# A change to a kernel

A Trainium2 kernel in raw Bass. Each change is traced through the code before it is run; then its result is given, and at the end why.

## The inputs

From the reference program:

~~~python
D_MODEL = 1024
BATCH = 1
SEQ = 1024
DEPTH = 1
DEC_BATCH = 8
DEC_SEQ = 4
PAST_LEN = 2048
PAGE_SIZE = 128
N_HEADS = 8
QK_NOPE = 64
QK_ROPE = 32
V_HEAD = 64
Q_RANK = 384
KV_RANK = 256
CONV_CH = 512
CONV_WIDTH = 31
D_ATT = N_HEADS * V_HEAD
D_MIX = D_ATT + CONV_CH
D_IN = Q_RANK + KV_RANK + QK_ROPE + 2 * CONV_CH
D_FF = 2816
PLE_DIM = 256
ROPE_BASE = 10000.0
EPS = 1e-6
Q_BLOCK = 128
SCALE = (QK_NOPE + QK_ROPE) ** -0.5
NEG_INF = -1e30
kernel_name = 'hymba_mla_conformer_macaron_ple_step'
~~~

The reference program's inputs, by name, type and shape:

~~~text
x_prompt: float32 [1, 1024, 1024]
x_sample: float32 [8, 4, 1024]
cache_ckv: float32 [1, 160, 128, 256]
cache_kpe: float32 [1, 160, 128, 32]
state_conv: float32 [1, 8, 30, 512]
page_table: int32 [8, 16]
p_prompt: float32 [1, 1, 1024, 256]
p_sample: float32 [1, 8, 4, 256]
g_ff1: float32 [1, 1024]
w1_gate: float32 [1, 1024, 2816]
w1_up: float32 [1, 1024, 2816]
w1_down: float32 [1, 2816, 1024]
g_mix: float32 [1, 1024]
w_in: float32 [1, 1024, 1696]
g_q: float32 [1, 384]
w_q_up: float32 [1, 384, 8, 96]
g_kv: float32 [1, 256]
w_uk: float32 [1, 256, 8, 64]
w_uv: float32 [1, 256, 8, 64]
conv_w: float32 [1, 31, 512]
conv_b: float32 [1, 512]
g_cn: float32 [1, 512]
b_cn: float32 [1, 512]
w_o: float32 [1, 1024, 1024]
g_ff2: float32 [1, 1024]
w2_gate: float32 [1, 1024, 2816]
w2_up: float32 [1, 1024, 2816]
w2_down: float32 [1, 2816, 1024]
g_ple: float32 [1, 1024]
w_pg: float32 [1, 1024, 1024]
b_pg: float32 [1, 1024]
w_pp: float32 [1, 256, 1024]
g_final: float32 [1024]
~~~

## The kernel

This version passes the check below. Parts that the changes do not touch are left out, as marked.

~~~python
from collections import namedtuple
from contextlib import ExitStack
import concourse.bass as bass
from concourse import mybir
P = 128
D_MODEL, SEQ, DEC_B, DEC_T = 1024, 1024, 8, 4
ROWS = SEQ + DEC_B * DEC_T
NRB = 3
RB = ROWS // NRB
KC = D_MODEL // P
D_FF = 2816
GROUPS = D_FF // (2 * P)
# ... lines 13 to 27 left out
RING = 6
# ... lines 29 to 34 left out
N_ALL = N_PLE + len(PLE_ORDER)
KH = KC // 2
BLK = KH * P
# ... lines 38 to 44 stand in the diff
FF_PROD = 2 * PROD0 + 2 * PROD * (GROUPS - 1)
FF_READ = 12 * GROUPS
FF_TAKE = FF_SCALED = 6 * (GROUPS - 1)
FF_SUMS = 10 * (GROUPS - 1)
FF_BLOCKS = 8 + 20 * (GROUPS - 1) + 4
PHASES = 2 + 3 * (GROUPS - 1) + 1
G_FF1, G_MIX, G_FF2, G_PLE, G_FIN = (KC * i for i in range(5))
# ... lines 52 to 58 left out
N_GAINS = W_CONV + CC * TAPS
# ... lines 60 to 66 left out
DOWN = NRB * KC
# ... lines 68 to 74 left out
for after, item in (((1, 0), "n1"), ((0, 1), "n2"), ((1, 2), "l0"), ((4, 2), "l1")):
# ... lines 76 to 83 left out
Y_PLE = Y_FF2 + DOWN * GROUPS + NRB
# ... lines 85 to 89 left out
PPT = TOK // PAGE
LOADS = 4 * TILES
UNITS = 2 * QB * PAIRS
# ... lines 93 to 98 stand in the diff
def gate_at(f, i, g):
    if g == 0:
        return At(f, i, GROUPS * f, FF_PROD * f, FF_READ * f, 0, 0, FF_BLOCKS * f, 0, PHASES * f)
    e = g - 1
    return At(f, i, GROUPS * f + g, FF_PROD * f + 2 * PROD0 + 2 * PROD * e, FF_READ * f + 12 * g, FF_TAKE * f + 6 * e,
              FF_SUMS * f + 10 * e, FF_BLOCKS * f + 8 + 20 * e, (8 + 20 * e) % BLKS, PHASES * f + 2 + 3 * e)
# ... lines 105 to 141 left out
C_ORDER = [("S", g, c) if k == 0 else ("V", g, c) for g in range(2) for k in range(2) for c in range(TILES)]
GLU_TAPS = (0, 0, 0, 3, 4, 2, 0, 4, 4, 2, 2, 3)
TAPS_AT = 3 * (2, 2, 3, 3, 3, 4, 4, 7) + (2, 2, 3, 3, 3, 3, 0, 0)
class Tally:
    def __init__(self, eng, sem):
        self.eng, self.sem, self.n, self.off = eng, sem, 0, 0
    def hit(self, ins):
        ins.then_inc(self.sem, 1)
# ... lines 150 to 152 left out
def program(nc, wstream, ffw, pairw, wpe_d, wn_d, ukT_d, xT, hist, gains, trig, ident_d, tri_d, smask_d, cache,
# ... lines 154 to 162 left out
    ones = sb(ctx, "ones", [P, P])
    gain = sb(ctx, "gain", [P, N_GAINS])
# ... lines 165 to 199 left out
    n32 = sb(za, "n32", [P, KC, RB])
    sq = sb(za, "sq", [P, KC, RB])
    red = sb(za, "red", [P, RB])
    rstd = sb(za, "rstd", [P, NRB, RB])
# ... lines 204 to 243 left out
    n_hi = sb(zn, "n_hi", [P, KC, ROWS], f32r)
    zy = scope()
    y_mid = sb(zy, "y_rows", [P, KC, ROWS])[:, :, RB:2 * RB]
    zy.close()
    n_lo = sb(zn, "n_lo", [P, KC, ROWS], f32r)
# ... lines 249 to 251 left out
    bhi, blo, bsum = {}, {}, {}
    def weight_block(i):
        bhi[i] = sb(zf, f"bhi{i}", [P, BLK], f32r)
# ... lines 255 to 257 left out
        blo[i] = sb(zf, f"blo{i}", [P, BLK], f32r)
# ... lines 259 to 262 left out
    H = sb(zf, "H", [P, 2, ROWS], f32r)
# ... lines 264 to 266 left out
    L = sb(zf, "L", [P, 2, ROWS], f32r)
# ... lines 268 to 282 left out
    y_last = [t[:, 0:2 * RB].rearrange("p (c n) -> p c n", c=2) for t in (raw[0], raw[1], y4, y6)]
# ... lines 284 to 307 left out
    ps = ctx.enter_context(nc.psum_tensor("ps", [P, 8, 512], f32))
    psf = ps[:, :, :].rearrange("p b n -> p (b n)")
    def sem(name):
        return ctx.enter_context(nc.semaphore(name))
# ... lines 312 to 322 left out
    one_ready, one_free = sem("one_ready"), sem("one_free")
    act_gate, gated = sem("act_gate"), sem("gated")
    hid_high, hid_ready = sem("hid_high"), sem("hid_ready")
    b_made, t_made, x_hi, x_ready = sem("b_made"), sem("t_made"), sem("x_hi"), sem("x_ready")
    s_made, blk_hi, blk_ready, prod = sem("s_made"), sem("blk_hi"), sem("blk_ready"), sem("prod")
    act_read, dve_read = sem("act_read"), sem("dve_read")
    q_scaled, g_silu, g_final = sem("q_scaled"), sem("g_silu"), sem("g_final")
# ... lines 330 to 335 stand in the diff
    lat_sq, lat_red, lat_root, lat_norm = sem("lat_sq"), sem("lat_red"), sem("lat_root"), sem("lat_norm")
    trig_in, pw_in = sem("trig_in"), [sem("pw_in0"), sem("pw_in1")]
    kpe_ready = sem("kpe_ready")
# ... lines 339 to 349 left out
        sem(n) for n in ("ln_sum", "ln_cent", "ln_sq", "ln_root", "ln_recip", "ln_scaled", "ln_act", "ln_hi", "ln_lo"))
# ... lines 351 to 359 left out
    def rows(r):
        return slice(r * RB, (r + 1) * RB)
    def cell(t, x):
        return t[:, x[0], rows(x[1])]
    def bank(b):
        return ps[:, b, 0:RB]
    def load_tile(eng, n, pg):
        kind, g, c = C_ORDER[n]
        if n >= 2:
            before = C_ORDER[n - 2]
            if before[0] == "S":
                eng.wait_ge(b_ready, B_ORDER.index(before) + 1)
            else:
                eng.wait_ge(c_used, TILES * before[1] + before[2] + 1)
# ... lines 374 to 382 left out
    def _(sp):
# ... lines 384 to 466 left out
            half(1, 0, x)
        ffn_stream(1, N_PLE)
# ... lines 469 to 479 stand in the diff
        nc.gpsimd.memset(ones[:, :], 1.0).then_inc(ready0, 1)
        nc.gpsimd.memset(stat[:, 23:24], EPS).then_inc(ready0, 1)
        nc.gpsimd.memset(stat[:, 16:17], 0.0).then_inc(pair_free, 2)
        nc.gpsimd.memset(stat[:, 17:18], 0.0).then_inc(one_free, 4)
        for r in range(NRB):
            pool.wait_ge(n32_ready, r + 1)
            pool.dma_start(hsave[:, :, rows(r)], h[:, :, rows(r)]).then_inc(h_saved, 16)
        pool.wait_ge(n_ready, 2 * NRB * KC)
# ... lines 488 to 509 left out
        for r in range(NRB):
            pool.wait_ge(ln_cent, r + 1)
            nc.gpsimd.tensor_tensor(lnsq[:, r, :, :], cacc[:, :, rows(r)], cacc[:, :, rows(r)], ALU.mult)\
# ... lines 513 to 529 stand in the diff
    @block.tensor
    def _(pe):
        def split_product(out, w_h, w_l, x_h, x_l, first, last, onto=False):
            nc.tensor.matmul(out, w_l, x_h, start=first, stop=False, skip_group_check=onto)
            nc.tensor.matmul(out, w_h, x_l, start=False, stop=False, skip_group_check=onto)
            return nc.tensor.matmul(out, w_h, x_h, start=False, stop=last, skip_group_check=onto)
        def contract(out, ring, r, chunks=KC, src=(n_hi, n_lo), cols=0, part=None, norm=None):
            for c in part or range(chunks):
                if norm is not None:
                    pe.wait_ge(n_ready, KC * (NRB * norm + r) + c + 1)
                w = slice(cols + c * P, cols + (c + 1) * P)
                last = split_product(out, whi[ring][:, w], wlo[ring][:, w], src[0][:, c, rows(r)],
                                     src[1][:, c, rows(r)], c == 0, c == chunks - 1)
            return last
        def row_sum(y, wait_sem, wait_val, src):
            pe.wait_ge(wait_sem, wait_val)
            pe.wait_ge(one_free, y + 1)
            nc.tensor.matmul(ps[:, 4 + y % 4, 0:RB], ones[:, :], src, start=True, stop=True).then_inc(one_ready, 1)
        def norm_sum(norm, r, y):
            row_sum(y, sq_summed, NRB * norm + r + 1, red[:, :])
        def ffn(f, y0, norm):
            def product(out, w, x_h, x_l, first, last, onto=False):
                for c in range(KH):
                    ins = split_product(out, bhi[w][:, c * P:(c + 1) * P], blo[w][:, c * P:(c + 1) * P], x_h(c), x_l(c),
                                        first and c == 0, last and c == KH - 1, onto)
                ins.then_inc(prod, 1)
# ... lines 556 to 558 left out
            def summed(out, w, name, first):
                pe.wait_ge(x_ready, len(T_USED) * f + T_USED.index(name) + 1)
                product(out, w, lambda c: XH[name][:, c, :], lambda c: XL[name][:, c, :], first, True, not first)
            def plain_unit(a, y=None):
                for r in range(NRB):
                    for fi in range(2):
# ... lines 565 to 567 left out
                        else:
                            b = bank(4 + (y + j) % 4)
                            if j < 4:
                                pe.wait_ge(one_free, y + j + 1)
                        if j >= 4:
                            pe.wait_ge(dve_read, a.read + j - 3)
                        for x, k_half in ((0, 0), (1, 1)) if fi == 0 else ((2, 1), (3, 0)):
                            pe.wait_ge(blk_ready, a.m + x + 1)
                            w = (a.slot + x) % BLKS
                            for c in range(KH * k_half, KH * (k_half + 1)):
                                if y is None:
                                    pe.wait_ge(n_ready, KC * (NRB * norm + r) + c + 1)
                                ins = split_product(b, bhi[w][:, c % KH * P:(c % KH + 1) * P],
# ... lines 581 to 630 left out
            def down_part(o, r, k, y, slot):
                w = slice(o % 4 * P, (o % 4 + 1) * P)
                b = (slot + 2 * (o // 4) + k) % BLKS
                return split_product(bank(4 + y % 4), bhi[b][:, w], blo[b][:, w], H[:, k, rows(r)], L[:, k, rows(r)],
                                     k == 0, k == 1)
            def down(d, y):
                pe.wait_ge(hid_ready, count(d.i, 3, 3 * (d.g + 1)))
                for half in range(2):
                    pe.wait_ge(blk_ready, count(d.i, 20, d.m + 2 * half + 2))
                    for r in range(NRB):
                        for o in range(4 * half, 4 * half + 4):
                            pe.wait_ge(one_free, count(d.i, DOWN, y + 1))
                            down_part(o, r, 0, y, d.slot)
                            down_part(o, r, 1, y, d.slot).then_inc(one_ready, 1)
                            y += 1
# ... lines 646 to 661 stand in the diff
                unit(gate_at(f, i, 1))
                down(down_at(f, i, 0), y0)
                unit(up_at(f, i, 1), y0 + DOWN)
            down_last(down_at(f, None, GROUPS - 1), y0 + DOWN * (GROUPS - 1))
# ... lines 666 to 896 left out
        for i, tile in enumerate(WIN_ORDER[:-len(GLU_LAT)]):
            y = Y_WIN + i
            if tile in ("n1", "n2"):
                norm_sum(1, int(tile[1]), y)
                continue
            if tile[0] == "l":
                latent_sum(int(tile[1]))
# ... lines 904 to 912 stand in the diff
                t = T_WIN + x
                pe.wait_ge(w_split, N_WIN + 6 + 2 * c + 1 + 1)
                pe.wait_ge(pair_free, t + 1)
                b = 2 * (t % 2)
                contract(ps[:, b, 0:RB], (2 * c) % RING, r)
                contract(ps[:, b + 1, 0:RB], (2 * c + 1) % RING, r).then_inc(pair_ready, 1)
# ... lines 919 to 928 left out
        def wo_tile(i, part):
# ... lines 930 to 933 left out
            pe.wait_ge(one_free, y + 1)
            last = contract(ps[:, 4 + y % 4, 0:RB], (N_WO + o) % RING, r,
                            part={"attention": range(0, CC), "convolution": range(CC, KC), "all": None}[part])
            if part != "attention":
                last.then_inc(one_ready, 1)
# ... lines 939 to 946 left out
        for i, tile in enumerate(WO_ORDER):
            y = Y_WO + i
            if tile in ("sum0", "sum1"):
                norm_sum(2, int(tile[-1]), y)
                continue
            wo_tile(i, "convolution" if i < 4 else "all")
        ffn(1, Y_FF2, 2)
        for i, (o, r) in enumerate(PLE_TILES):
# ... lines 955 to 960 stand in the diff
            pe.wait_ge(w_split, N_PLE + PLE_ORDER.index(f"p{r}") + 1)
# ... lines 962 to 969 stand in the diff
    @block.scalar
    def _(act):
        def high(n, ring):
            act.wait_ge(raw_in[n % RAW], 16 * (n // RAW + 1))
            nc.scalar.activation(whi[ring][:, :], raw[n % RAW][:, :], ACT.Copy).then_inc(w_hi, 1)
        def squares(norm, r, sem_, val, src=h, dst=sq, ready=sq_ready, summed=sq_summed):
            act.wait_ge(sem_, val)
            kk = NRB * norm + r
            if kk:
                act.wait_ge(summed, kk)
            nc.scalar.activation(dst[:, :, :], src[:, :, rows(r)], ACT.Square).then_inc(ready, 1)
        def norm_high(r):
            act.wait_ge(n32_ready, r + 1)
            nc.scalar.activation(n_hi[:, :, rows(r)], n32[:, :, :], ACT.Copy).then_inc(n_high, KC)
        def gain_high(g0, r):
            for c in range(KC):
                nc.scalar.activation(n_hi[:, c, rows(r)], h[:, c, rows(r)], ACT.Copy,
                                     scale=gain[:, g0 + c:g0 + c + 1]).then_inc(n_high, 1)
        def norm_root(r, y):
            act.wait_ge(one_ready, y + 1)
            nc.scalar.activation(rstd[:, r, :], ps[:, 4 + y % 4, 0:RB], ACT.Sqrt, scale=1.0 / D_MODEL,
                                 bias=stat[:, 23:24]).then_inc(root, 1)
        def embed_high(r):
            n = N_PLE + PLE_ORDER.index(f"p{r}")
            act.wait_ge(raw_in[n % RAW], 16 * (n // RAW + 1))
            nc.scalar.activation(hid_hi[:, :, rows(r)], raw[n % RAW][:, 0:VC * RB].rearrange("p (c n) -> p c n", c=VC),
                                 ACT.Copy).then_inc(w_hi, 1)
# ... lines 997 to 1001 left out
        def operand_high(f, name):
            act.wait_ge(t_made, len(SUMMED) * f + SUMMED.index(name) + 1)
            nc.scalar.activation(XH[name][:, :, :], XF[name][:, :, :], ACT.Copy).then_inc(x_hi, 1)
        def consumed(a, n):
            act.wait_ge(prod, count(a.i, 22, a.prod + n))
        def raw_high(a, k, x=None):
            x = k if x is None else x
            act.wait_ge(half_in[x], count(a.i, 48, 16 * (a.phase + 1)))
            nc.scalar.activation(bhi[(a.slot + k) % BLKS][:, :], half_raw[x], ACT.Copy).then_inc(blk_hi, 1)
        def sum_high(a, k):
            act.wait_ge(s_made, count(a.i, 10, a.sums + {2: 3, 3: 4, 4: 5, 6: 3}[k]))
            w = (a.slot + k) % BLKS
            nc.scalar.activation(bhi[w][:, :], s4[:, :] if k == 6 else bsum[w][:, :], ACT.Copy).then_inc(blk_hi, 1)
        def take(a, n, b, t, x):
            consumed(a, n)
            nc.scalar.activation(cell(t, x), bank(b), ACT.Copy).then_inc(act_read, 1)
        def silu(a, x):
            if a.g % GROUPS == 0 and a.i is None:
                act.wait_ge(dve_read, a.read + x + 1)
                t = TILE0[x]
            else:
                if x in (0, 2, 3):
                    act.wait_ge(q_scaled, count(a.i, 3, a.take // 2 + {0: 1, 2: 2, 3: 3}[x]))
                else:
                    act.wait_ge(dve_read, count(a.i, 12, a.read + x + 1))
                t = TILES7[x]
            nc.scalar.activation(cell(G, t), cell(G, t), ACT.Silu).then_inc(g_silu, 1)
        def hid(b, r):
            if b.g % GROUPS == 0 and b.i is None:
                act.wait_ge(dve_read, b.read + 2 * r + 2)
            elif r == 0:
                act.wait_ge(gated, count(b.i, 3, b.take // 2 - 1 + 3))
            else:
                act.wait_ge(dve_read, count(b.i, 12, b.read + 4 + r))
            nc.scalar.activation(H[:, :, rows(r)], U[:, :, rows(r)], ACT.Copy).then_inc(hid_high, 1)
# ... lines 1037 to 1055 left out
        def group(f, i, g, y0):
# ... lines 1057 to 1059 left out
            after = gate_at(f, i, g + 1) if i is not None or g < GROUPS - 1 else None
# ... lines 1061 to 1087 left out
            act.wait_ge(one_ready, count(i, DOWN, y + DOWN // 2))
            raw_high(b, 1)
            sum_high(b, 2)
            act.wait_ge(one_ready, count(i, DOWN, y + DOWN))
# ... lines 1092 to 1102 left out
        def groups(f, y0):
            with act.Fori(0, GROUPS - 2) as i:
                group(f, i, 1, y0)
            group(f, None, GROUPS - 1, y0)
            b = up_at(f, None, GROUPS - 1)
            hid(b, 1)
            hid(b, 2)
        def first_up_blocks(f):
            a, b = gate_at(f, None, 0), up_at(f, None, 0)
            for x in range(1, HALVES):
                consumed(a, 4 + x)
# ... lines 1114 to 1134 stand in the diff
        act.wait_ge(ready0, 2)
        first = gate_at(0, None, 0)
        raw_high(first, 0)
        act.wait_ge(gain_in, 16)
        for c in range(KC):
            if c % 2 == 0:
                act.wait_ge(x0_in[c // 2], 16)
            nc.scalar.activation(n_hi[:, c, rows(0)], h[:, c, rows(0)], ACT.Copy,
                                 scale=gain[:, G_FF1 + c:G_FF1 + c + 1]).then_inc(n_high, 1)
# ... lines 1144 to 1161 left out
        silu(first, 2)
        silu(first, 3)
        norm_root(2, Y_NORM1 + 2)
        first_up(0)
        groups(0, Y_FF1)
        high(N_WIN, 0)
        high(N_WIN + 1, 1)
# ... lines 1169 to 1176 stand in the diff
        high(N_WIN + 4, 4)
        squares(1, 2, one_free, 4 + Y_WIN)
        high(N_WIN + 5, 5)
        norm_root(1, Y_WIN + WIN_ORDER.index("n1"))
        norm_high(1)
        norm_root(2, Y_WIN + WIN_ORDER.index("n2"))
        norm_high(2)
        def lat_squares(x):
            r, m = divmod(x, 2)
            n_src, c = ((cq, QC), (ckv, VC))[m]
            act.wait_ge(one_free, 4 + Y_WIN + WIN_ORDER.index(((2, 4)[m], r)) + 1)
            act.wait_ge(n_ready, 2 * NRB * KC)
            act.wait_ge(sq_summed, 2 * NRB)
            if x:
                act.wait_ge(lat_norm, x)
            nc.scalar.activation(sqs[:, 0:c, :], n_src[:, :, rows(r)], ACT.Square).then_inc(lat_sq, 1)
        def win_high(j):
            if j < 12:
                act.wait_ge(one_ready, Y_WIN + WIN_ORDER.index((j - 6, 2)) + 1)
# ... lines 1196 to 1208 left out
        def lat_root_(x):
            y = Y_WIN + WIN_ORDER.index(f"l{x}")
            act.wait_ge(one_ready, y + 1)
# ... lines 1212 to 1400 left out
        for o in range(RING, KC):
            act.wait_ge(one_ready, Y_WO + WO_ORDER.index((o - RING, NRB - 1)) + 1)
# ... lines 1403 to 1411 left out
        act.wait_ge(one_ready, wo_y((3, 2)) + 1)
# ... lines 1413 to 1415 left out
        act.wait_ge(one_ready, wo_y((5, 2)) + 1)
# ... lines 1417 to 1437 left out
        squares(3, 1, one_free, 4 + y + 2 * KC)
        gain_high(G_PLE, 1)
        act.wait_ge(one_ready, Y_PLE - 2)
        high(N_PLE + PLE_ORDER.index("g1"), PLE_RING["g1"])
        embed_high(1)
        high(N_PLE + PLE_ORDER.index("g2"), PLE_RING["g2"])
# ... lines 1444 to 1449 stand in the diff
        for i, (o, r) in enumerate(PLE_TILES):
            t = T_PLE + i
            act.wait_ge(ple_scaled, i + 1)
            nc.scalar.activation(gu[:, t % 2, 0, :], gu[:, t % 2, 0, :], ACT.Sigmoid,
                                 bias=gain[:, B_PG + o:B_PG + o + 1]).then_inc(act_gate, 1)
            if i == 0:
# ... lines 1456 to 1462 stand in the diff
            if i == 4:
                high(N_PLE + PLE_ORDER.index("pp1"), PLE_RING["pp1"])
            if i == 5:
                norm_root(2, Y_PLE - 1)
# ... lines 1467 to 1474 stand in the diff
                act.wait_ge(sq_summed, 4 * NRB + 2)
                nc.scalar.activation(sq[:, 0:4, :], h[:, 0:4, rows(NRB - 1)], ACT.Square).then_inc(sq_ready, 1)
            if i >= 21:
                last_square(i - 17)
            if i in (17, 21):
                norm_root((i - 17) // 4, Y_PLE + (i - 17) // 4)
            if i == 21:
                for c in range(4, KC):
                    gained(y_mid[:, c, :], c, 1)
# ... lines 1484 to 1490 left out
    def _(ve):
# ... lines 1492 to 1496 left out
        def norm_sum(norm, r, y):
            ve.wait_ge(sq_ready, NRB * norm + r + 1)
            if y is not None:
                ve.wait_ge(one_ready, y + 1)
            nc.vector.tensor_tensor(sq[:, 0:4, :], sq[:, 0:4, :], sq[:, 4:8, :], ALU.add).then_inc(sq_half, 1)
            ve.wait_ge(sq_half, 2 * (NRB * norm + r) + 1)
            nc.vector.tensor_tensor(sq[:, 0:2, :], sq[:, 0:2, :], sq[:, 2:4, :], ALU.add).then_inc(sq_half, 1)
            ve.wait_ge(sq_half, 2 * (NRB * norm + r) + 2)
            nc.vector.tensor_tensor(red[:, :], sq[:, 0, :], sq[:, 1, :], ALU.add).then_inc(sq_summed, 1)
        def norm_recip(norm, r):
            ve.wait_ge(root, NRB * norm + r + 1)
            nc.vector.reciprocal(rstd[:, r, :], rstd[:, r, :]).then_inc(one_free, 1)
        def norm_scale(norm, r, y, g0):
            ve.wait_ge(one_free, 4 + y + 1)
            for c in range(KC):
                last = nc.vector.scalar_tensor_tensor(out=n32[:, c, :], in0=h[:, c, rows(r)],
                                                      scalar=gain[:, g0 + c:g0 + c + 1], in1=rstd[:, r, :],
                                                      op0=ALU.mult, op1=ALU.mult)
            last.then_inc(n32_ready, 1)
        def norm_low(r):
            ve.wait_ge(n_high, KC * (NRB + r + 1))
            nc.vector.tensor_tensor(n_lo[:, :, rows(r)], n32[:, :, :], n_hi[:, :, rows(r)].bitcast(f32),
                                    ALU.subtract).then_inc(n_ready, KC)
        def gain_low(norm, r, g0):
            for c in range(KC):
                ve.wait_ge(n_high, KC * (NRB * norm + r) + c + 1)
                nc.vector.scalar_tensor_tensor(out=n_lo[:, c, rows(r)], in0=h[:, c, rows(r)],
                                               scalar=gain[:, g0 + c:g0 + c + 1],
                                               in1=n_hi[:, c, rows(r)].bitcast(f32), op0=ALU.mult,
                                               op1=ALU.subtract).then_inc(n_ready, 1)
        def add_tile(o, r, y, factor, base=0):
            ve.wait_ge(one_ready, base + (y + 1))
            nc.vector.scalar_tensor_tensor(out=h[:, o, rows(r)], in0=ps[:, 4 + y % 4, 0:RB], scalar=factor,
                                           in1=h[:, o, rows(r)], op0=ALU.mult, op1=ALU.add).then_inc(one_free, 1)
        def embed_low(r):
            n = N_PLE + PLE_ORDER.index(f"p{r}")
            ve.wait_ge(w_hi, n + 1)
            nc.vector.tensor_tensor(hid_lo[:, :, rows(r)], raw[n % RAW][:, 0:VC * RB].rearrange("p (c n) -> p c n", c=VC),
                                    hid_hi[:, :, rows(r)].bitcast(f32), ALU.subtract).then_inc(w_split, 1)
        def operand_sum(f, name):
            n = SUMMED.index(name)
            if n == 0:
                ve.wait_ge(b_made, KH * (f + 1))
            else:
                ve.wait_ge(t_made, len(SUMMED) * f + n)
            left, op = {"T3": ("T1", ALU.subtract), "T1": ("T1", ALU.subtract), "T2": ("T1", ALU.add),
                        "T4": ("T2", ALU.subtract)}[name]
            k_half, r = {"T3": (1, 1), "T1": (0, 0), "T2": (1, 1), "T4": (1, 0)}[name]
            for c in range(KH):
                g0 = (G_FF1, G_FF2)[f] + KH * k_half + c
                last = nc.vector.scalar_tensor_tensor(out=XF[name][:, c, :], in0=h[:, KH * k_half + c, rows(r)],
                                                      scalar=gain[:, g0:g0 + 1], in1=XF[left][:, c, :],
                                                      op0=ALU.mult, op1=op)
# ... lines 1550 to 1555 stand in the diff
            ve.wait_ge(prod, count(a.i, 22, a.prod + n))
        def block_low(a, k, src):
            w = (a.slot + k) % BLKS
            ve.wait_ge(blk_hi, count(a.i, 20, a.m + k + 1))
            nc.vector.tensor_tensor(blo[w][:, :], src, bhi[w][:, :].bitcast(f32), ALU.subtract).then_inc(blk_ready, 1)
        def raw_low(a, k, x=None):
            block_low(a, k, half_raw[k if x is None else x])
# ... lines 1563 to 1567 left out
        def sums_first(a):
# ... lines 1569 to 1571 left out
            nc.vector.tensor_tensor(bsum[w][:, :], A21, A22, ALU.add).then_inc(s_made, 1)
            arrived(a, 0)
            ve.wait_ge(s_made, count(a.i, 10, a.sums + 1))
            nc.vector.tensor_tensor(bsum[w][:, :], bsum[w][:, :], A11, ALU.subtract).then_inc(s_made, 1)
            arrived(a, 1)
            ve.wait_ge(s_made, count(a.i, 10, a.sums + 2))
            nc.vector.tensor_tensor(s4[:, :], A12, bsum[w][:, :], ALU.subtract).then_inc(s_made, 1)
        def sums_second(a):
            nc.vector.tensor_tensor(bsum[(a.slot + 3) % BLKS][:, :], A11, A21, ALU.subtract).then_inc(s_made, 1)
        def sums_third(a):
            nc.vector.scalar_tensor_tensor(out=bsum[(a.slot + 4) % BLKS][:, :], in0=A21, scalar=-1.0, in1=A22,
                                           op0=ALU.mult, op1=ALU.subtract).then_inc(s_made, 1)
        def add_bank(a, n, b, t, x):
# ... lines 1585 to 1588 left out
            nc.vector.tensor_tensor(cell(t, TILES7[x]), cell(t, TILES7[x]), bank(b), ALU.add).then_inc(dve_read, 1)
        def scale(a, x):
            ve.wait_ge(dve_read, count(a.i, 12, a.read + x + 1))
            t = TILES7[x]
            nc.vector.tensor_tensor(cell(G, t), cell(G, t), rstd[:, t[1], :], ALU.mult).then_inc(q_scaled, 1)
        def scale_from(b, t):
            nc.vector.tensor_tensor(cell(G, t), bank(b), rstd[:, t[1], :], ALU.mult).then_inc(dve_read, 1)
        def scale_again(a, r):
            if a.g % GROUPS == 0 and a.i is None:
                n = 2 * r + 2
            else:
                n = (4, 5, 6)[r]
            ve.wait_ge(g_silu, count(a.i, 6, 6 * a.g + n))
            g = G[:, :, rows(r)]
            nc.vector.tensor_tensor(g, g, rstd[:, r:r + 1, :].broadcast_to([P, 2, RB]), ALU.mult).then_inc(g_final, 1)
        def gate_with(b, x):
            t = TILES7[x]
            ve.wait_ge(dve_read, count(b.i, 12, b.read + x + 1))
            nc.vector.tensor_tensor(cell(U, t), cell(U, t), cell(G, t), ALU.mult).then_inc(gated, 1)
        def gate_from(b, t):
            nc.vector.tensor_tensor(cell(U, t), bank(b), cell(G, t), ALU.mult).then_inc(dve_read, 1)
        def hid_low_part(b, r):
            ve.wait_ge(hid_high, count(b.i, 3, 3 * b.g + r + 1))
            nc.vector.tensor_tensor(L[:, :, rows(r)], U[:, :, rows(r)], H[:, :, rows(r)].bitcast(f32), ALU.subtract)\
                .then_inc(hid_ready, 1)
        def add_down(i, o, r, y):
# ... lines 1615 to 1620 stand in the diff
                add_down(i, 4 * half + rest % 4, rest // 4, y0 + x)
        def group(f, i, g, y0):
            t, a, b, d = up_at(f, i, g - 1), gate_at(f, i, g), up_at(f, i, g), down_at(f, i, g - 1)
            if i is not None:
                t = b._replace(g=b.g - 1, prod=b.prod - 22, read=b.read - 12, take=b.take - 6)
            after = gate_at(f, i, g + 1) if i is not None or g < GROUPS - 1 else None
            last_down = down_at(f, None, GROUPS - 1)
            y = y0 + DOWN * (g - 1)
# ... lines 1629 to 1703 left out
        def groups(f, y0):
# ... lines 1705 to 1709 left out
            hid_low_part(b, 2)
        def first_gate(a, j):
            consumed(a, (1, 2, 3, 4, 6, 8)[j])
            scale_from(j % 4, TILE0[j])
        def first_up(f, y0):
            a, b, after = gate_at(f, None, 0), up_at(f, None, 0), gate_at(f, None, 1)
            def up_tile(j):
                consumed(b, (1, 2, 3, 4, 6, 8)[j])
# ... lines 1718 to 1746 stand in the diff
        for c in range(KC):
            ve.wait_ge(n_high, c + 1)
            nc.vector.scalar_tensor_tensor(out=n_lo[:, c, rows(0)], in0=h[:, c, rows(0)],
                                           scalar=gain[:, G_FF1 + c:G_FF1 + c + 1], in1=n_hi[:, c, rows(0)].bitcast(f32),
                                           op0=ALU.mult, op1=ALU.subtract).then_inc(n_ready, 1)
            if c == KH - 1:
                raw_low(first, 1)
        raw_low(first, 2)
# ... lines 1755 to 1760 left out
        ve.wait_ge(one_free, 4 + Y_NORM1 + 1)
# ... lines 1762 to 1767 left out
        ve.wait_ge(one_free, 4 + Y_NORM1 + 2)
        first_gate(first, 2)
        first_gate(first, 3)
        for x in range(1, HALVES):
            raw_low(up_at(0, None, 0), x)
        scale_again(first, 1)
        norm_recip(0, 2)
        ve.wait_ge(one_free, 4 + Y_NORM1 + 3)
        first_gate(first, 4)
        first_gate(first, 5)
# ... lines 1778 to 1797 stand in the diff
        low(N_WIN + 4, 4)
        def take(j, r):
            yy = Y_WIN + WIN_ORDER.index((j, r))
            ve.wait_ge(one_ready, yy + 1)
            dst = (cq[:, j, rows(r)] if j < QC else ckv[:, j - QC, rows(r)] if j < QC + VC else kpe[:, rows(r)])
            src = ps[:, 4 + yy % 4, 0:RB] if j < QC + VC else ps[0:ROPE, 4 + yy % 4, 0:RB]
            nc.vector.tensor_copy(dst, src).then_inc(one_free, 1)
# ... lines 1805 to 1813 left out
        def lat_apply(i):
# ... lines 1815 to 1818 left out
            nc.vector.reciprocal(sqs[:, 1, :], sqs[:, 1, :]).then_inc(one_free, 1)
            ve.wait_ge(one_free, 4 + yy + 1)
# ... lines 1821 to 1825 left out
        def glu(c, r):
# ... lines 1827 to 1829 left out
            if r < NRB - 1:
                v = vext[:, c, HIST + r * RB:HIST + (r + 1) * RB]
                nc.vector.tensor_tensor(v, v, ps[:, b, 0:RB], ALU.mult).then_inc(pair_free, 1)
            else:
# ... lines 1834 to 1836 left out
                nc.vector.tensor_tensor(v, v, ps[:, b, SEQ - r * RB:RB].rearrange("p (b t) -> p b t", b=DEC_B),
                                        ALU.mult).then_inc(pair_free, 1)
# ... lines 1839 to 2127 left out
        ve.wait_ge(one_free, 4 + wo_y("sum1") + 1)
# ... lines 2129 to 2135 left out
        scale_again(first, 1)
        for x in range(1, HALVES):
            raw_low(up_at(1, None, 0), x)
        norm_recip(2, 2)
        ve.wait_ge(one_free, 4 + Y_FF2)
        first_gate(first, 4)
        first_gate(first, 5)
# ... lines 2143 to 2160 stand in the diff
        norm_sum(3, 1, y + 2 * KC)
        def last_add(c, out, done):
# ... lines 2163 to 2168 stand in the diff
            nc.vector.tensor_tensor(gu[:, t % 2, 0, :], ps[:, 2 * (t % 2), 0:RB], rstd[:, r, :], ALU.mult)\
                .then_inc(ple_scaled, 1)
            ve.wait_ge(act_gate, t + 1)
            nc.vector.tensor_tensor(gu[:, t % 2, 1, :], gu[:, t % 2, 0, :], ps[:, 2 * (t % 2) + 1, 0:RB], ALU.mult)\
                .then_inc(pair_free, 1)
            ve.wait_ge(pair_free, 2 + t + 1)
            nc.vector.tensor_tensor(h[:, o, rows(r)], h[:, o, rows(r)], gu[:, t % 2, 1, :], ALU.add)\
                .then_inc(ple_added, 1)
            if i == 0:
                embed_low(2)
# ... lines 2179 to 2187 stand in the diff
                low(N_PLE + PLE_ORDER.index("pp1"), PLE_RING["pp1"])
            if i == 5:
                gain_low(3, 2, G_PLE)
            if i == 6:
                norm_recip(3, 2)
            if i == 7:
                ve.wait_ge(one_free, 4 + Y_PLE)
            if 8 <= i < 12:
                x = f"g{i - 4}"
# ... lines 2197 to 2204 stand in the diff
                half = 2 * (5 * NRB - 1)
                ve.wait_ge(sq_ready, 5 * NRB)
# ... lines 2207 to 2225 stand in the diff
           conv_w, conv_b, g_cn, b_cn, w_o, g_ff2, w2_gate, w2_up, w2_down,
           g_ple, w_pg, b_pg, w_pp, g_final):
# ... lines 2228 to 2296 left out
    ins = dict(wstream=stream, ffw=halves, pairw=pairw, wpe=wpe, wn=wn, ukT=ukT, xT=xT, hist=hist, gains=gains, trig=trig.astype(f),
# ... lines 2298 to 2319 left out
~~~

## The check

Each version is built for the chip and then run in the instruction-level simulator with its race detector on. The run must end, and the outputs must be finite and agree with the reference within bounds. A version can fail by a data race, a semaphore race, a deadlock, NaN or inf, wrong values, a read of memory that it has not written, or a refusal by the build. The simulator fills memory that was never written with NaN and refuses most reads of bytes that still belong to an earlier tile.

## Change 1, to the kernel above

~~~diff
--- before.py
+++ after.py
@@ -38,7 +38,7 @@
 BLKS = 5
 HALVES = 4
 SUMMED = ("T3", "T1", "T2", "T4")
-T_USED = ("T2", "T3", "T1", "T4")
+T_USED = ("T3", "T2", "T1", "T4")
 TILE0 = ((0, 0), (1, 0), (0, 1), (1, 1), (0, 2), (1, 2))
 TILES7 = ((0, 0), (0, 2), (1, 1), (1, 0), (0, 1), (1, 2))
 PROD0, PROD = 8, 11
@@ -93,6 +93,16 @@
 STEPS = QB * PAIRS
 Z_PRO = 17
 Z_PAIR = 7
+LAST_FREE = ([*range(14), 16, 14, 15, *range(17, 25)], [*range(16), 17, 18, 19, 16, *range(20, 25)])
+def last_bank(f, q, y):
+    if q < 16:
+        other = q % 8 >= 4
+    else:
+        other = q >= 17 + 4 * (1 - f) - (1 - f) and q < 21 + 3 * (1 - f)
+    return (q - (q > 16)) % 4 if other else 4 + (y + q) % 4
+def last_freed(f, q, y):
+    before = [p for p in range(q) if last_bank(f, p, y) == last_bank(f, q, y)]
+    return LAST_FREE[f].index(before[-1]) + 1 if before else q + 1 - 4
 def count(i, per, n):
     return n if i is None else per * i + n
 At = namedtuple("At", "f i g prod read take sums m slot phase")
@@ -330,6 +340,7 @@
     ptab_in = sem("ptab_in")
     sq_ready, sq_half, sq_summed = sem("sq_ready"), sem("sq_half"), sem("sq_summed")
     root = sem("root")
+    n32_half = sem("n32_half")
     n32_ready, n_high, n_ready = sem("n32_ready"), sem("n_high"), sem("n_ready")
     ple_scaled, ple_added = sem("ple_scaled"), sem("ple_added")
     y_out, y_tail, y_gained, y_scaled = sem("y_out"), sem("y_tail"), sem("y_gained"), sem("y_scaled")
@@ -469,11 +480,8 @@
         for n in range(N_PLE + RAW, N_ALL):
             sp.wait_ge(w_split, n - RAW + 1)
             weights(n)
-        for i in (0, 2, 1, 3):
-            if i < 2:
-                sp.wait_ge(n32_ready, NRB + 1 + i + 1)
-            else:
-                sp.wait_ge(y_scaled, i)
+        for i in range(4):
+            sp.wait_ge(n32_ready, NRB + 1 + i + 1)
             sp.dma_start(yT[:, 2 * i:2 * i + 2, rows(NRB - 1)], y_last[i]).then_inc(y_tail, 16)
     @block.gpsimd
     def _(pool):
@@ -513,17 +521,10 @@
                 .then_inc(ln_sq, 1)
         pool.wait_ge(n32_ready, NRB + 1)
         pool.dma_start(yT[:, :, rows(0)], n32[:, :, :]).then_inc(y_out, 16)
-        pool.wait_ge(y_gained, KC)
-        pool.wait_ge(one_free, 4 + Y_PLE + 2)
-        nc.gpsimd.tensor_tensor(y_mid, y_mid, rstd[:, 1:2, :].broadcast_to([P, KC, RB]), ALU.mult).then_inc(y_scaled, 1)
-        pool.wait_ge(y_scaled, 1)
-        pool.dma_start(yT[:, :, rows(1)], y_mid).then_inc(y_out, 16)
-        pool.wait_ge(one_free, 4 + Y_PLE + 3)
-        for i in (2, 3):
-            pool.wait_ge(y_gained, KC + 2 * (i - 1))
-            nc.gpsimd.tensor_tensor(y_last[i], y_last[i], rstd[:, NRB - 1:NRB, :].broadcast_to([P, 2, RB]), ALU.mult)\
-                .then_inc(y_scaled, 1)
-        pool.wait_ge(y_out, 16 * (NRB - 1))
+        for x in range(2):
+            pool.wait_ge(y_scaled, x + 1)
+            pool.dma_start(yT[:, KH * x:KH * (x + 1), rows(1)], y_mid[:, KH * x:KH * (x + 1), :]).then_inc(y_out, 16)
+        pool.wait_ge(y_out, 16 * NRB)
         pool.wait_ge(y_tail, 16 * len(y_last))
         pool.wait_ge(out_state, 16 * (2 + CC))
         pool.wait_ge(kpe_out, 16)
@@ -646,16 +647,25 @@
             def down_last(d, y):
                 pe.wait_ge(dve_read, FF_READ * (f + 1))
                 pe.wait_ge(blk_ready, d.m + 4)
-                for r in range(NRB):
-                    if r == NRB - 1:
-                        norm_sum(norm + 1, 0, y)
-                        y += 1
-                    pe.wait_ge(hid_ready, 3 * GROUPS * (f + 1) - NRB + r + 1)
-                    for o in range(KC):
-                        pe.wait_ge(one_free, y + 1)
-                        down_part(o, r, 0, y, d.slot)
-                        down_part(o, r, 1, y, d.slot).then_inc(one_ready, 1)
-                        y += 1
+                for q in range(DOWN + 1):
+                    b = last_bank(f, q, y)
+                    if LAST_FREE[f][max(last_freed(f, q, y), 1) - 1] == 2 * KC:
+                        pe.wait_ge(root, NRB * (norm + 1) + 1)
+                    else:
+                        pe.wait_ge(one_free, 4 + y + last_freed(f, q, y))
+                    if q == 2 * KC:
+                        pe.wait_ge(sq_summed, NRB * (norm + 1) + 1)
+                        nc.tensor.matmul(bank(b), ones[:, :], red[:, :], start=True, stop=True).then_inc(one_ready, 1)
+                        continue
+                    r, o = divmod(q - (q > 2 * KC), KC)
+                    if o == 0:
+                        pe.wait_ge(hid_ready, 3 * GROUPS * (f + 1) - NRB + r + 1)
+                    for x in range(2):
+                        w = slice(o % 4 * P, (o % 4 + 1) * P)
+                        k = (d.slot + 2 * (o // 4) + x) % BLKS
+                        ins = split_product(bank(b), bhi[k][:, w], blo[k][:, w], H[:, x, rows(r)], L[:, x, rows(r)],
+                                            x == 0, x == 1)
+                    ins.then_inc(one_ready, 1)
             plain_unit(gate_at(f, None, 0))
             plain_unit(up_at(f, None, 0), y0)
             with pe.Fori(0, GROUPS - 1) as i:
@@ -904,9 +914,10 @@
                 continue
             j, r = tile
             pe.wait_ge(w_split, N_WIN + j + 1)
-            pe.wait_ge(n_ready, KC * (NRB + r + 1))
-            pe.wait_ge(one_free, y + 1)
-            contract(ps[:, 4 + y % 4, 0:RB], j % RING, r).then_inc(one_ready, 1)
+            if i:
+                pe.wait_ge(n_ready, KC * (NRB + r + 1))
+            pe.wait_ge(one_free, y + 1 if i > 2 else y - 3)
+            contract(ps[:, 4 + y % 4, 0:RB], j % RING, r, norm=None if i else 1).then_inc(one_ready, 1)
         for c in range(CC):
             for r in range(NRB):
                 x = c * NRB + r
@@ -955,6 +966,8 @@
             t = T_PLE + i
             pe.wait_ge(w_split, N_PLE + PLE_ORDER.index(f"g{o}") + 1)
             pe.wait_ge(pair_free, t + 1)
+            if i < 2:
+                pe.wait_ge(one_free, 4 + Y_PLE - (9, 6)[i])
             pe.wait_ge(n_ready, KC * (3 * NRB + r + 1))
             b = 2 * (t % 2)
             contract(ps[:, b, 0:RB], PLE_RING[f"g{o}"], r)
@@ -962,8 +975,8 @@
             pe.wait_ge(w_split, N_PLE + PLE_ORDER.index(f"pp{o // 4}") + 1)
             contract(ps[:, b + 1, 0:RB], PLE_RING[f"pp{o // 4}"], r, VC, (hid_hi, hid_lo),
                      (o % 4) * VC * P).then_inc(pair_ready, 1)
-            if i in (1, 4):
-                norm_sum(3, 1 + i // 4, Y_PLE - 2 + i // 4)
+            if i in (2, 5):
+                norm_sum(3, 1 + i // 5, Y_PLE - 2 + i // 5)
             if i in (17, 21):
                 norm_sum(4, (i - 17) // 4, Y_PLE + (i - 17) // 4)
         norm_sum(4, 2, Y_PLE + 2)
@@ -1114,21 +1127,21 @@
                 raw_high(b, x)
         def first_up(f):
             a, b, after = gate_at(f, None, 0), up_at(f, None, 0), gate_at(f, None, 1)
+            silu(a, 4)
+            silu(a, 5)
+            consumed(a, 8)
+            raw_high(after, 0)
             operand_high(f, "T3")
             operand_high(f, "T1")
-            silu(a, 4)
-            silu(a, 5)
             operand_high(f, "T2")
-            operand_high(f, "T4")
-            hid(b, 0)
-            consumed(a, 8)
-            raw_high(after, 0)
             consumed(b, 5)
             raw_high(after, 1)
             consumed(b, 6)
             sum_high(after, 2)
+            operand_high(f, "T4")
             consumed(b, 7)
             sum_high(after, 3)
+            hid(b, 0)
         act.dma_start(gain[:, :], gains).then_inc(gain_in, 16)
         for i in range(KC // 2):
             act.dma_start(h[:, 2 * i:2 * i + 2, rows(0)], xT[:, 2 * i:2 * i + 2, rows(0)]).then_inc(x0_in[i], 16)
@@ -1169,8 +1182,11 @@
         y = Y_FF1 + DOWN * (GROUPS - 1)
         squares(1, 0, one_free, 4 + y + KC)
         norm_root(0, y + 2 * KC)
-        squares(1, 1, one_free, 4 + y + 2 * KC)
-        norm_high(0)
+        squares(1, 1, one_free, 4 + y + 2 * KC + 1)
+        for x in range(2):
+            c = slice(KH * x, KH * (x + 1))
+            act.wait_ge(n32_half if x == 0 else n32_ready, 1)
+            nc.scalar.activation(n_hi[:, c, rows(0)], n32[:, c, :], ACT.Copy).then_inc(n_high, KH)
         act.wait_ge(one_free, 4 + Y_WIN)
         high(N_WIN + 2, 2)
         high(N_WIN + 3, 3)
@@ -1444,6 +1460,14 @@
         def gained(dst, c, r):
             nc.scalar.activation(dst, h[:, c, rows(r)], ACT.Copy, scale=gain[:, G_FIN + c:G_FIN + c + 1])\
                 .then_inc(y_gained, 1)
+        def half_squares(r, x):
+            sq_half_c = slice(KH * x, KH * (x + 1))
+            if x == 0:
+                act.wait_ge(sq_summed, 4 * NRB + r)
+            act.wait_ge(ple_added, 4 * r + 4 + 4 * NRB * x)
+            ins = nc.scalar.activation(sq[:, sq_half_c, :], h[:, sq_half_c, rows(r)], ACT.Square)
+            if x:
+                ins.then_inc(sq_ready, 1)
         def last_square(c):
             act.wait_ge(ple_added, 2 * 4 * NRB - KC + c + 1)
             nc.scalar.activation(sq[:, c, :], h[:, c, rows(NRB - 1)], ACT.Square).then_inc(sq_ready, 1)
@@ -1456,7 +1480,7 @@
                 embed_high(2)
                 high(N_PLE + PLE_ORDER.index("g3"), PLE_RING["g3"])
                 squares(3, 2, one_free, 4 + Y_PLE - 2)
-            if i == 1:
+            if i == 2:
                 norm_root(1, Y_PLE - 2)
             if i == 3:
                 gain_high(G_PLE, 2)
@@ -1467,8 +1491,12 @@
             if 8 <= i < 12:
                 x = f"g{i - 4}"
                 high(N_PLE + PLE_ORDER.index(x), PLE_RING[x])
-            if i in (15, 19):
-                squares(4, (i - 15) // 4, ple_added, i + 1)
+            if i in (14, 15, 18, 19):
+                half_squares((i - 14) // 4, i % 4 - 2)
+            if i == 16:
+                act.wait_ge(ple_added, 4 * NRB)
+                for c in range(4):
+                    gained(y_last[c // 2][:, c % 2, :], c, NRB - 1)
             if i == 20:
                 for c in range(4):
                     gained(y_mid[:, c, :], c, 1)
@@ -1550,6 +1578,8 @@
             last.then_inc(t_made, 1)
         def operand_low(f, name):
             ve.wait_ge(x_hi, len(SUMMED) * f + SUMMED.index(name) + 1)
+            if name in ("T1", "T2"):
+                ve.wait_ge(t_made, len(SUMMED) * f + SUMMED.index({"T1": "T2", "T2": "T4"}[name]) + 1)
             nc.vector.tensor_tensor(XL[name][:, :, :], XF[name][:, :, :], XH[name][:, :, :].bitcast(f32), ALU.subtract)\
                 .then_inc(x_ready, 1)
         def consumed(a, n):
@@ -1615,6 +1645,12 @@
             ve.wait_ge(one_ready, count(i, DOWN, y + 1))
             nc.vector.scalar_tensor_tensor(out=h[:, o, rows(r)], in0=bank(4 + y % 4), scalar=0.5,
                                            in1=h[:, o, rows(r)], op0=ALU.mult, op1=ALU.add).then_inc(one_free, 1)
+        def add_last(f, y, lo, hi):
+            for q in range(lo, hi):
+                r, o = divmod(q - (q > 2 * KC), KC)
+                ve.wait_ge(one_ready, y + q + 1)
+                nc.vector.scalar_tensor_tensor(out=h[:, o, rows(r)], in0=bank(last_bank(f, q, y)), scalar=0.5,
+                                               in1=h[:, o, rows(r)], op0=ALU.mult, op1=ALU.add).then_inc(one_free, 1)
         def adds(i, y0, lo, hi):
             for x in range(lo, hi):
                 half, rest = divmod(x, DOWN // 2)
@@ -1718,29 +1754,29 @@
                 ve.wait_ge(g_final, 3 * a.g + j // 2 + 1)
                 gate_from(4 + (y0 + j) % 4, TILE0[j])
             up_tile(0)
+            scale_again(a, 2)
             operand_sum(f, "T3")
             up_tile(1)
             operand_sum(f, "T1")
-            scale_again(a, 2)
+            raw_low(after, 0)
             up_tile(2)
             operand_sum(f, "T2")
             operand_low(f, "T3")
             up_tile(3)
             operand_sum(f, "T4")
-            operand_low(f, "T1")
-            hid_low_part(b, 0)
             operand_low(f, "T2")
-            raw_low(after, 0)
             raw_low(after, 1)
             up_tile(4)
             sums_first(after)
+            operand_low(f, "T1")
             sum_low(after, 2)
             consumed(b, 7)
             sums_second(after)
+            up_tile(5)
+            sums_third(after)
             sum_low(after, 3)
             operand_low(f, "T4")
-            up_tile(5)
-            sums_third(after)
+            hid_low_part(b, 0)
         ve.wait_ge(gain_in, 16)
         first = gate_at(0, None, 0)
         raw_low(first, 0)
@@ -1778,20 +1814,29 @@
         first_up(0, Y_FF1)
         groups(0, Y_FF1)
         y = Y_FF1 + DOWN * (GROUPS - 1)
-        for o in range(KC):
-            add_down(None, o, 0, y + o)
+        add_last(0, y, 0, KC)
         low(N_WIN, 0)
         low(N_WIN + 1, 1)
         norm_sum(1, 0, None)
-        for o in range(KC):
-            add_down(None, o, 1, y + KC + o)
+        add_last(0, y, KC, 14)
         norm_recip(1, 0)
-        norm_scale(1, 0, y + 2 * KC, G_MIX)
-        for o in range(4):
-            add_down(None, o, 2, y + 2 * KC + 1 + o)
-        norm_low(0)
-        for o in range(4, KC):
-            add_down(None, o, 2, y + 2 * KC + 1 + o)
+        ve.wait_ge(one_free, 4 + y + 15)
+        for c in range(KC):
+            if c == KH:
+                add_last(0, y, 14, 2 * KC)
+            last = nc.vector.scalar_tensor_tensor(out=n32[:, c, :], in0=h[:, c, rows(0)],
+                                                  scalar=gain[:, G_MIX + c:G_MIX + c + 1], in1=rstd[:, 0, :],
+                                                  op0=ALU.mult, op1=ALU.mult)
+            if c == KH - 1:
+                last.then_inc(n32_half, 1)
+        last.then_inc(n32_ready, 1)
+        add_last(0, y, 17, 19)
+        for x in range(2):
+            c = slice(KH * x, KH * (x + 1))
+            ve.wait_ge(n_high, KC * NRB + KH * (x + 1))
+            nc.vector.tensor_tensor(n_lo[:, c, rows(0)], n32[:, c, :], n_hi[:, c, rows(0)].bitcast(f32), ALU.subtract)\
+                .then_inc(n_ready, KH)
+            add_last(0, y, (19, 22)[x], (22, 25)[x])
         norm_sum(1, 1, y + 2 * KC)
         low(N_WIN + 2, 2)
         low(N_WIN + 3, 3)
@@ -2143,18 +2188,16 @@
         first_up(1, Y_FF2)
         groups(1, Y_FF2)
         y = Y_FF2 + DOWN * (GROUPS - 1)
-        for o in range(KC):
-            add_down(None, o, 0, y + o)
+        add_last(1, y, 0, KC)
         low(N_PLE + PLE_ORDER.index("pp0"), PLE_RING["pp0"])
         low(N_PLE + PLE_ORDER.index("g0"), PLE_RING["g0"])
         norm_sum(3, 0, None)
-        for o in range(KC):
-            add_down(None, o, 1, y + KC + o)
+        add_last(1, y, KC, 2 * KC)
         gain_low(3, 0, G_PLE)
+        add_last(1, y, 17, 20)
         norm_recip(3, 0)
         embed_low(0)
-        for o in range(KC):
-            add_down(None, o, 2, y + 2 * KC + 1 + o)
+        add_last(1, y, 20, 25)
         low(N_PLE + PLE_ORDER.index("g1"), PLE_RING["g1"])
         embed_low(1)
         low(N_PLE + PLE_ORDER.index("g2"), PLE_RING["g2"])
@@ -2163,6 +2206,12 @@
             ve.wait_ge(sq_ready, 5 * NRB + c - 3)
             ve.wait_ge(sq_half, 2 * (5 * NRB - 1) + c - 2)
             nc.vector.tensor_tensor(out, sq[:, 0, :], sq[:, c, :], ALU.add).then_inc(done, 1)
+        def middle(x):
+            c = slice(KH * x, KH * (x + 1))
+            ve.wait_ge(one_free, 4 + Y_PLE + 2)
+            ve.wait_ge(y_gained, 4 + KH * (x + 1))
+            nc.vector.tensor_tensor(y_mid[:, c, :], y_mid[:, c, :], rstd[:, 1:2, :].broadcast_to([P, KH, RB]), ALU.mult)\
+                .then_inc(y_scaled, 1)
         for i, (o, r) in enumerate(PLE_TILES):
             t = T_PLE + i
             ve.wait_ge(pair_ready, t + 1)
@@ -2179,9 +2228,8 @@
                 low(N_PLE + PLE_ORDER.index("g3"), PLE_RING["g3"])
             if i == 1:
                 gain_low(3, 1, G_PLE)
-            if i == 2:
+            if i == 3:
                 norm_recip(3, 1)
-            if i == 3:
                 norm_sum(3, 2, Y_PLE - 2)
                 ve.wait_ge(one_free, 4 + Y_PLE - 1)
             if i == 4:
@@ -2197,8 +2245,8 @@
                 low(N_PLE + PLE_ORDER.index(x), PLE_RING[x])
             if i in (15, 20):
                 norm_sum(4, i // 20, None if i == 15 else Y_PLE)
-            if i in (17, 21):
-                norm_recip(4, (i - 17) // 4)
+            if i == 17:
+                norm_recip(4, 0)
             if i == 18:
                 norm_scale(4, 0, Y_PLE, G_FIN)
             if i == 21:
@@ -2207,19 +2255,21 @@
                 nc.vector.tensor_tensor(sq[:, 0:2, :], sq[:, 0:2, :], sq[:, 2:4, :], ALU.add).then_inc(sq_half, 1)
                 ve.wait_ge(sq_half, half + 1)
                 nc.vector.tensor_tensor(sq[:, 0, :], sq[:, 0, :], sq[:, 1, :], ALU.add).then_inc(sq_half, 1)
+                norm_recip(4, 1)
             if i >= 22:
                 last_add(i - 18, sq[:, 0, :], sq_half)
+            if i == 22:
+                middle(0)
         last_add(KC - 2, sq[:, 0, :], sq_half)
         ve.wait_ge(one_ready, Y_PLE + 2)
         last_add(KC - 1, red[:, :], sq_summed)
+        middle(1)
         norm_recip(4, 2)
         ve.wait_ge(one_free, 4 + Y_PLE + 3)
-        for c in range(4):
-            last = nc.vector.scalar_tensor_tensor(out=y_last[c // 2][:, c % 2, :], in0=h[:, c, rows(NRB - 1)],
-                                                  scalar=gain[:, G_FIN + c:G_FIN + c + 1], in1=rstd[:, NRB - 1, :],
-                                                  op0=ALU.mult, op1=ALU.mult)
-            if c % 2:
-                last.then_inc(n32_ready, 1)
+        for x in range(4):
+            ve.wait_ge(y_gained, (2, 4, KC + 6, KC + 8)[x])
+            nc.vector.tensor_tensor(y_last[x], y_last[x], rstd[:, NRB - 1:NRB, :].broadcast_to([P, 2, RB]), ALU.mult)\
+                .then_inc(n32_ready, 1)
     ctx.close()
 def kernel(x_prompt, x_sample, cache_ckv, cache_kpe, state_conv, page_table, p_prompt, p_sample,
            g_ff1, w1_gate, w1_up, w1_down, g_mix, w_in, g_q, w_q_up, g_kv, w_uk, w_uv,
~~~

### Trace

1. Hunks in order.
 - `T_USED` becomes T3, T2, T1, T4 (`x_ready` indices).
 - New `LAST_FREE`, `last_bank`, `last_freed` (PSUM banks 0-7, `one_free`).
 - New semaphore `n32_half`.
 - SP: four tail DMAs, all on `n32_ready`.
 - Pool: `y_mid` and `y_last` multiplies removed; two half DMAs on `y_scaled`; `y_out` total 16*NRB.
 - PE `down_last` rewritten over 25 steps; first WIN tiles wait for less; PLE tiles 0 and 1 gain a `one_free` wait; norm sums move to i = 2 and 5.
 - ACT: `first_up` reordered, `n_hi` rows 0 in halves, `half_squares`, early `gained` into `y_last[0:2]`, `norm_root(1)` at i = 2.
 - DVE: extra `t_made` waits, `add_last`, reordered `first_up`, split norm scale, `middle`, multiplies for `y_last`.

2. Banks for f=0. q 0-3 use 4+(y+q)%4, q 4-7 use 0-3, q 8-11 repeat the first set and q 12-15 use 0-3 again. q=16 takes the bank of q=8, and q 17-19 those of q 9-11. For q 20-23, `(q - 1) % 4` gives 3, 0, 1, 2. q=24 takes the bank of q=16. For f=1, q 17-20 use banks 0-3, q 21-23 take those of q 9-11, and q=24 that of q=16.

3. Does `LAST_FREE` match the DVE release order? f=0: `add_last(0, y, 0, KC)`, then KC to 14, `norm_recip(1, 0)`, 14 and 15, 17 and 18, 19-21, 22-24. That is 0..13, 16, 14, 15, 17..24. f=1: 0..15, 17-19, the reciprocal, 20..24. Both match.

4. PE waits for f=0. q=0 has no predecessor: 4+y-3 = y+1, the old formula. q=4 waits for 4+y+1. Banks 0-3 were last read by the unit products, and `pe.wait_ge(dve_read, FF_READ * (f + 1))` stands first. q=16 needs release 9. q=20 reuses bank 3 from q=15, index 16, so release 17. q=21 needs 13, q=22 needs 14, q=23 needs 16. q=24 follows q=16, so it waits `root` >= 4, incremented by the ACT instruction that reads that bank; the reciprocal touches only `rstd`. For f=1, q=17..20 need 13, 14, 15, 16; `LAST_FREE[1][14]` is 14, so no false `root` branch is taken. q=24 waits `root` >= 10, given `ffn(1, Y_FF2, 2)`.

5. Can this section cycle? DVE needs `root` before adding 14 and 15 (f=0). `root` needs q=16, which needs release 9 and `sq_summed` 4; DVE gives both first. PE q=20 needs release 17, after the first half of the norm scale, which waits only for `one_free` 4+y+15: releases 0..13 and the reciprocal itself. No cycle. That wait also orders the updated `h` rows 0 and `rstd` before the scale.

6. `squares(1, 1, one_free, 4 + y + 2 * KC + 1)` waits for 17 releases, covering q 8..15 despite the late 14 and 15. For f=1 the old 16 releases are exactly 0..15. Both close.

7. Halved `n_hi`/`n_lo`. `n32_half` rises after c=3 and `n32_ready` after c=7. ACT increments `n_high` by 4 twice, and DVE waits 28 and 32 before each subtraction. PE tile 0 waits n_ready 25..28 for c 0..3, met by the first increment to 28, then 29..32. Later row-0 tiles wait for 32. Counts agree.

8. WIN tiles 0 and 1 wait `y - 3`, with Y_WIN equal to the phase base plus 25. This means 18 and 19 releases. Their banks were last used by q=17 and 18, at list positions 18 and 19. Tile 3 waits for all 25, which q=24 needs. The later pair tiles on banks 0-3 come after that. Closed.

9. PLE tiles. With Y_PLE = base + 27, i=0 waits for 18 releases, including q 17 and 18 (banks 0, 1); i=1 waits for 21, including q 19 and 20 (banks 2, 3). This suits an even T_PLE. The line defining T_PLE is left out, so that parity stays unproved. The norm-sum rows Y_PLE-2 and Y_PLE-1 use the banks of q 21 and 22 and require 22 and 23 releases, which include them.

10. Moved norm 3 sums. PE sums row 1 after tile 2; ACT takes the root at i=2; DVE takes the reciprocal at i=3 and then `norm_sum(3, 2, Y_PLE - 2)`. PE sums row 2 after tile 5, ACT roots at i=5, DVE inverts at i=6 and waits at i=7. Taking r to change every four tiles, as the `ple_added` arithmetic implies, `rstd` rows 1 and 2 are ready for tiles 4 and 8.

11. `first_up`. `x_hi` order stays T3, T1, T2, T4 on both sides. `operand_low` runs T3, T2, T1, T4, matching `T_USED`. The T2 low waits `t_made` 4, and `operand_sum(f, "T4")` is earlier; the T1 low waits 3, also earlier. `scale_again(a, 2)` needs six silus, now first on ACT, whose `dve_read` came from `first_gate(..., 5)`.

12. Could `raw_low(after, 0)` before `up_tile(2)` block? It needs blk_hi 9, from ACT after `consumed(a, 8)`; the gate unit precedes the up unit on PE. `raw_low(after, 1)` needs ACT past the T2 high (t_made 3, done) and up product 5, which needs only the first up read. The release rule on SP for the halves is left out. Slots: after.slot is 3, so sum 2 writes slot 0 after product 6, sum 3 slot 1 after product 7, sum 4 slot 2 after `up_tile(5)` (product 8). `blk_ready` order stays 0, 1, 2, 3; `s_made` order is unchanged. `hid_low_part(b, 0)` still precedes parts 1 and 2 in `hid_ready`. The left-out alias layout cannot be judged, though ACT operand writes only move later.

13. `half_squares`: i=14 waits sq_summed 12 and ple_added 4; i=15 waits 16; i=18 waits 13 and 8; i=19 waits 20. Only x=1 increments `sq_ready`, after the earlier half on ACT's FIFO. DVE sums at 15 and 20. Each half's tiles are finished and `sq` is no longer read.

14. Early `gained` into `raw[0]`, `raw[1]` at i=16: are the raw weights still read? The last shown low is at DVE i=11. ACT at i=16 already waited ple_scaled 17, after those lows on DVE's queue. `h` rows 2, c 0..3 are covered by ple_added 12.

15. `y_gained`: 4 at i=16, 8 at i=20, 12 at i=21, then 16 from lines partly left out. `middle(0)` waits 8, `middle(1)` waits 12; the tail waits 2, 4, 14, 16, the last two the old pool thresholds plus four. `middle(0)` at i=22 also waits for the second norm-4 reciprocal, issued at i=21. That needs PE's sum after tile 21 and ACT's root at i=21; neither needs a later DVE step.

16. Output. `y_scaled` reaches 2, each half is sent after its multiply, and `y_out` totals 48 = 16*NRB. SP waits n32_ready 5..8; `norm_scale(4, 0)` leaves 4 and DVE adds four. The `rstd` row 2 read follows `one_free` 4+Y_PLE+3. All multiply operands are SBUF fp32, legal on VectorE.

17. Weighing. Every printed count closes. The riskiest accesses are the down tiles moved onto banks 0-3, closed by `pe.wait_ge(one_free, 4 + y + last_freed(f, q, y))` with a matching release list, and for PLE by the (9, 6) wait. T_PLE's parity and the hidden aliases leave some risk. The forecast is a pass.

Verdict before the run: it passes the check (chance of passing: 82 in 100).

### Result

The version passed the check.

## Why change 1 passed

A near version failed with a data race:

~~~text
PsumBankConflict: PSUM bank conflict (core 0): PE WRITE(ps) and the earlier DVE READ(ps) both use PSUM bank 0, partitions 0-31, and nothing orders them: the earlier instruction is DVE instruction #2336 and engine PE is only synchronized with DVE instructions through #2333.
[cut]
~~~

From that version to this one:

~~~diff
--- before.py
+++ after.py
@@ -100,5 +100,5 @@
     else:
         other = q >= 17 + 4 * (1 - f) - (1 - f) and q < 21 + 3 * (1 - f)
-    return q % 4 if other else 4 + (y + q) % 4
+    return (q - (q > 16)) % 4 if other else 4 + (y + q) % 4
 def last_freed(f, q, y):
     before = [p for p in range(q) if last_bank(f, p, y) == last_bank(f, q, y)]
@@ -968,5 +968,5 @@
             pe.wait_ge(pair_free, t + 1)
             if i < 2:
-                pe.wait_ge(one_free, 4 + Y_PLE - 2 - 8 + 2 * i + (2 if i == 0 else 1))
+                pe.wait_ge(one_free, 4 + Y_PLE - (9, 6)[i])
             pe.wait_ge(n_ready, KC * (3 * NRB + r + 1))
             b = 2 * (t % 2)
~~~

The easiest place to break is the hand-over of banks 0-3 from the last down tiles of f=1 to PLE tiles 0 and 1. `(q - (q > 16)) % 4` puts q=17..20 on banks 0, 1, 2, 3. `LAST_FREE[1]` releases them at positions 17, 18, 19 and 21, because the reciprocal takes 20. With Y_PLE = base + 27, `4 + Y_PLE - (9, 6)[i]` asks for 18 and 21 releases, exactly the last reader of banks 0-1 and of banks 2-3.

The near version used `q % 4`, so q=17..20 sat on banks 1, 2, 3, 0, and its waits asked for 19 and 20 releases. Tile 0 could therefore start on bank 0 before the add of q=20, release 21. The message fits: the 19th release is the add of q=19, likely DVE #2333. Then come the reciprocal, `embed_low(0)` and the add of q=20, #2336. The PE writer is likely the first matmul of PLE tile 0.

The deciding rule is in the message: PE and DVE accesses to one bank and partitions must be ordered. The PSUM skill page says the same per bank × quadrant: a collision raises an error and is not arbitrated. The other printed counts also close, such as `root` for q=24.

On a chip. No chip run of this version is shown, and a pass in the simulator leaves that open.

The trace in hindsight. The forecast was right. Steps 2, 3 and 9 decided it: the bank map, the release list, and the 18 and 21 releases before PLE tiles 0 and 1. Step 9 left the parity of T_PLE open; the near message points to even, since bank 0 was hit with PE synchronized only through DVE #2333, likely the 19th release, which is tile 0's wait. Step 8 took Y_WIN as base plus 25 without a printed definition, and step 12 left the SP release rule and the buffer aliases unseen. The pass shows no simulator fault there but does not print those lines.

To carry over. When PSUM tiles move to other banks, list for each bank its last reader in the consumer's real release order, counting other increments such as the reciprocal, and check that the next phase's first wait reaches that position.
